# A change to a kernel

A Trainium2 kernel in Tile for eight cores. Each change is traced through the code before it is run; then its result is given, and at the end why.

## The inputs

From the reference program:

~~~python
D_MODEL = 1024
BATCH = 1
SEQ = 512
DEPTH = 1
D_MIX = D_MODEL
HEAD_DIM = 64
D_POOL = D_MIX // 4
D_CONV = D_MIX // 4
D_NSA = D_MIX // 2
N_POOL_GROUPS = 4
POOL_GROUP = D_POOL // N_POOL_GROUPS
POOL_WINDOWS = (2, 4, 8, 16)
CONV_WIDTH = 3
N_HEADS = D_NSA // HEAD_DIM
N_KV = 2
GROUP = N_HEADS // N_KV
D_KV = N_KV * HEAD_DIM
CMP_BLOCK = 32
CMP_STRIDE = 16
CMP_HIDDEN = 128
SLC_BLOCK = 64
N_SELECT = 16
N_LOCAL = 2
WINDOW = 512
Q_BLOCK = 128
N_BUCKETS = 32
MAX_DISTANCE = 128
ALPHA = (2 * DEPTH) ** 0.25
BETA = (8 * DEPTH) ** -0.25
LN_EPS = 1e-5
NEG = -1e30
FORCED = 1e9
PROJ_SIZES = (D_POOL, D_POOL,
              D_CONV, D_CONV, D_CONV, D_CONV,
              D_NSA, D_KV, D_KV, D_KV, D_KV, D_KV, D_KV, 3 * N_HEADS, D_NSA)
D_PROJ = sum(PROJ_SIZES)
kernel_name = 'hymba_pool_conv_nsa_deepnorm'
_drawn_inputs = setup_float32
def setup_float32(seed: int = 0) -> dict:
    key = jax.random.key(0)
    ks = jax.random.split(key, 16)
    f = jnp.float32
    nrm = lambda k, s: jax.random.normal(k, s, f)
    return {
        'x': nrm(ks[0], (BATCH, SEQ, D_MODEL)),
        'w_in': nrm(ks[1], (DEPTH, D_MODEL, D_PROJ)) * D_MODEL ** -0.5,
        'w_out': nrm(ks[2], (DEPTH, D_MIX, D_MODEL)) * (D_MIX ** -0.5 * BETA),
        'pool_w': nrm(ks[3], (DEPTH, N_POOL_GROUPS, POOL_GROUP, POOL_GROUP)) * POOL_GROUP ** -0.5,
        'pool_scale': 1.0 + 0.1 * nrm(ks[4], (DEPTH, D_POOL)),
        'conv_w': nrm(ks[5], (DEPTH, CONV_WIDTH, D_CONV)) * CONV_WIDTH ** -0.5,
        'cmp_pe_k': 0.1 * nrm(ks[6], (DEPTH, CMP_BLOCK, HEAD_DIM)),
        'cmp_w1_k': nrm(ks[7], (DEPTH, CMP_BLOCK * HEAD_DIM, CMP_HIDDEN)) * (CMP_BLOCK * HEAD_DIM) ** -0.5,
        'cmp_w2_k': nrm(ks[8], (DEPTH, CMP_HIDDEN, HEAD_DIM)) * (2.0 * CMP_HIDDEN ** -0.5),
        'cmp_pe_v': 0.1 * nrm(ks[9], (DEPTH, CMP_BLOCK, HEAD_DIM)),
        'cmp_w1_v': nrm(ks[10], (DEPTH, CMP_BLOCK * HEAD_DIM, CMP_HIDDEN)) * (CMP_BLOCK * HEAD_DIM) ** -0.5,
        'cmp_w2_v': nrm(ks[11], (DEPTH, CMP_HIDDEN, HEAD_DIM)) * (2.0 * CMP_HIDDEN ** -0.5),
        'rel_bias': 0.5 * nrm(ks[12], (N_BUCKETS, N_HEADS)),
        'ln_g': 1.0 + 0.02 * nrm(ks[13], (DEPTH, D_MODEL)),
        'ln_b': 0.02 * nrm(ks[14], (DEPTH, D_MODEL)),
    }
def setup_float32(seed=0):
    import zlib
    import numpy as np
    out = dict(_drawn_inputs(seed))
    spreads = {}
    factors = {'pool_scale': 4.648,
     'cmp_pe_k': 25.372,
     'cmp_pe_v': 5.549,
     'rel_bias': 3.026,
     'ln_g': 7.517,
     'ln_b': 7.879}
    for name, (base, spread) in spreads.items():
        noise = np.random.default_rng([zlib.crc32(name.encode()), seed]).standard_normal(out[name].shape)
        drawn = base * np.exp(spread * noise) if base else spread * noise
        out[name] = __import__('jax').numpy.asarray(drawn.astype(out[name].dtype))
    for name, factor in factors.items():
        out[name] = (out[name] * factor).astype(out[name].dtype)
    return out
def setup_inputs():
    return {k: jnp.asarray(v).astype(jnp.bfloat16) for k, v in setup_float32(0).items()}
~~~

## The kernel

This version passes the check below.

~~~python
import math
import ml_dtypes
import numpy as np
import concourse.bass as bass
from concourse import mybir
from concourse.libnrt import (
    PhysicalAddress,
    get_dma_mask_from_physical,
    logical_to_physical_core_id,
)
BF = mybir.dt.bfloat16
F32 = mybir.dt.float32
ACT = mybir.ActivationFunctionType
ALU = mybir.AluOpType
ALPHA = 2.0 ** 0.25
NEG = -1e30
VLEN = 640 + 992
def input_shard_spec():
    all8 = ("core_a", "core_b", "hbm")
    return {
        "pool_w": (None, ("core_a", "core_b"), None, "hbm"),
        "pool_scale": (None, all8),
        "conv_w": (None, None, all8),
        "rel_bias": (None, all8),
        "cmp_w1_k": (None, ("core_b", "hbm"), None),
        "cmp_w1_v": (None, ("core_b", "hbm"), None),
        "cmp_pe_k": (None, ("core_b", "hbm"), None),
        "cmp_pe_v": (None, ("core_b", "hbm"), None),
    }
def _bucket(n):
    n = max(n, 0)
    if n < 16:
        return n
    v = np.float32(np.log(np.float32(n) / np.float32(16.0)))
    large = 16 + int(np.float32(v / np.float32(math.log(8.0))) * np.float32(16))
    return min(large, 31)
def _onehot():
    oh = np.zeros((33, VLEN), np.float32)
    for i in range(640):
        d = 511 - i
        oh[_bucket(d) if d >= 0 else 32, i] = 1.0
    for i in range(992):
        d = i - 511
        oh[_bucket(d) if d >= 0 else 32, 640 + i] = 1.0
    return oh.astype(ml_dtypes.bfloat16)
class Route:
    def __init__(self, arm, rank):
        logical = arm.logical - arm.logical % 8 + rank
        phys = logical_to_physical_core_id(logical, arm.node_id_4, trn_type="TRN2")
        pa = PhysicalAddress.from_phys(phys)
        self.pnc, self.rid = pa.pnc, pa.rid
        self.mask = get_dma_mask_from_physical(arm.pa.phys, phys)
def _engines(mask, taken, n):
    free = [e for e in range(16) if (mask & ~taken) >> e & 1][:n]
    assert len(free) == n
    return sum(1 << e for e in free)
def _sends(arm, items, n):
    taken, out = 0, []
    for rank, src, dst, sem in items:
        r = Route(arm, rank)
        m = _engines(r.mask, taken, n)
        taken |= m
        out.append(bass.RemoteDMATransfer(
            dma_engine_mask=m, srcs=[src],
            dsts=[bass.Dst(dst, rid=r.rid, pnc=r.pnc, write_sem=sem.sem)],
            alu_op=bass.HOSTGEN_ALU_COPY))
    return out
def kernel(tc, ins, outs):
    nc = tc.nc
    x, w_in, w_out, out = ins["x"][0], ins["w_in"][0], ins["w_out"][0], outs[0][0]
    POOL = [mybir.EngineType.Pool]
    onehot_d = nc.inline_tensor(_onehot(), name="onehot_const")
    p = np.arange(128)
    pair_d = nc.inline_tensor((0.25 * (p[:, None] % 32 == p[None, :] % 32)).astype(np.float32), name="pair_const")
    hi = np.float32(ml_dtypes.bfloat16(ALPHA))
    al = np.zeros((64, 32), np.float32)
    al[np.arange(32), np.arange(32)] = hi
    al[np.arange(32) + 32, np.arange(32)] = np.float32(ALPHA) - hi
    alpha_d = nc.inline_tensor(al.astype(ml_dtypes.bfloat16), name="alpha_const")
    band = np.zeros((8, 128, 3, 128), np.float32)
    for c in range(8):
        w = (2, 4, 8, 16)[c // 2]
        d = p[None, :] - p[:, None]
        inside = (d >= 0) & (d < w)
        eye = (d == 0).astype(np.float32)
        band[c, :, 0] = inside / np.minimum(p + 1, w)[None, :] - eye
        band[c, :, 1] = inside / w - eye
        d = d + 128
        band[c, :, 2] = ((d >= 0) & (d < w)) / w
    band_d = nc.inline_tensor((0.5 * band).astype(ml_dtypes.bfloat16), name="band_const")
    vec_d = nc.dram_tensor("bias_vec", [VLEN], BF)
    w_r = w_in.rearrange("(k p) c -> p k c", p=128)
    with (
        tc.sbuf_pool(name="sb", bufs=1) as sb,
        tc.sbuf_pool(name="wk", bufs=8) as wk,
        tc.psum_pool(name="ps", bufs=1) as ps,
        tc.manual_schedule(),
    ):
        def bank(name, shape=(128, 512), dt=F32, tag="bank", bufs=4):
            return ps.tile(list(shape), dt, name=name, tag=tag, bufs=bufs)
        onehot = sb.tile([33, VLEN], BF, name="onehot")
        relb = sb.tile([33, 1], BF, name="relb")
        pe = sb.tile([8, 128], BF, name="pe")
        xs = [sb.tile([128, 1024], BF, name=f"xs{n}") for n in range(4)]
        w1 = sb.tile([128, 8, 128], BF, name="w1")
        w2 = sb.tile([128, 8, 99], BF, name="w2")
        w3 = sb.tile([128, 8, 128], BF, name="w3")
        w4 = sb.tile([128, 8, 128], BF, name="w4")
        def wload(dst, lo, n, off):
            nc.sync.dma_start(out=dst[:, :, lo:lo + n], in_=w_r[:, :, bass.ds(off, n)])
        def xload(eng, n):
            eng.dma_start(out=xs[n][:], in_=x[n * 128:(n + 1) * 128, :])
        nc.vector.memset(relb[:], NEG)
        xload(nc.scalar, 0)
        nc.scalar.dma_start(out=relb[0:32, :], in_=ins["rel_bias"][:, :])
        nc.scalar.dma_start(out=onehot[:], in_=onehot_d[:, :])
        xload(nc.scalar, 1)
        pid_s = nc.sync.partition_id()
        j = pid_s % 4
        g = pid_s // 4
        nz = (j + 3) // 4
        offa = j * 128 + nz * 128 + g * 64 + 2048
        offb = j * 128 + nz * 256 + g * 64 + 2176
        wload(w1, 0, 64, offa)
        wload(w1, 64, 64, offb)
        xload(nc.sync, 2)
        xload(nc.sync, 3)
        ident = sb.tile([128, 128], BF, name="ident")
        flip = sb.tile([128, 128], BF, name="flip")
        valid = sb.tile([128, 4], F32, name="valid")
        zero = sb.tile([128, 512], BF, name="zero")
        warm = sb.tile([128, 1], F32, name="warm")
        fin = sb.tile([128, 2, 8, 256], BF, name="fin")
        nc.vector.memset(warm[:], 0.0)
        nc.vector.memset(ident[:], 1.0)
        nc.vector.memset(flip[:], 1.0)
        nc.vector.memset(valid[:], 1.0)
        nc.vector.memset(zero[:].bitcast(F32), 0.0)
        nc.gpsimd.dma_start(out=pe[:, 0:64], in_=ins["cmp_pe_k"][0])
        nc.gpsimd.dma_start(out=pe[:, 64:128], in_=ins["cmp_pe_v"][0])
        nc.gpsimd.affine_select(out=ident[:], in_=ident[:], pattern=[[1, 128]], compare_op=ALU.is_equal, fill=0.0, base=0, channel_multiplier=-1)
        nc.gpsimd.affine_select(out=flip[:], in_=flip[:], pattern=[[1, 128]], compare_op=ALU.is_equal, fill=0.0, base=-127, channel_multiplier=1)
        nc.gpsimd.affine_select(out=valid[:], in_=valid[:], pattern=[[128, 4]], compare_op=ALU.is_ge, fill=0.0, base=-31, channel_multiplier=1)
        nc.scalar.activation(warm[:], warm[:], ACT.Exp)
        V = sb.tile([128, 4, 2, 65], BF, name="V")
        nc.gpsimd.memset(V[:, :, :, 64:65], 1.0)
        vc = sb.tile([31, 65], BF, name="vc")
        nc.gpsimd.memset(vc[:, 64:65], 1.0)
        half = sb.tile([128, 1], F32, name="half")
        nc.gpsimd.memset(half[:], -0.5)
        eps = sb.tile([128, 2], F32, name="eps")
        nc.gpsimd.memset(eps[:, 0:1], 0.0)
        nc.gpsimd.memset(eps[:, 1:2], 1e-5)
        u = sb.tile([128, 514], BF, name="u")
        nc.gpsimd.memset(u[64:96, 0:2], 0.0)
        junk = bank("junk", tag="o", bufs=2)
        def idle(n, t=junk):
            for _ in range(n):
                nc.tensor.matmul(t[:], lhsT=zero[:, 0:128], rhs=zero[:], start=True, stop=True)
        kvl = sb.tile([128, 512], BF, name="kvl")
        xT = sb.tile([128, 2, 8, 256], BF, name="xT")
        def xturn(n):
            h, c = n // 2, n % 2 * 128
            pa = bank(f"pxa{n}", (128, 5, 128), BF, tag="pt", bufs=2)
            pb = bank(f"pxb{n}", (128, 3, 128), BF)
            for k in range(8):
                to = pa[:, k, :] if k < 5 else pb[:, k - 5, :]
                nc.tensor.transpose(to, xs[n][:, k * 128:(k + 1) * 128], ident[:])
            nc.vector.tensor_copy(xT[:, h, 0:5, c:c + 128], pa[:])
            nc.scalar.copy(xT[:, h, 5:8, c:c + 128], pb[:])
        def proj(w, m, name, h=None, ks=range(8), p=None, **where):
            if p is None:
                p = bank(name, (128, 512) if h is None else (128, 256), **where)
            for k in ks:
                rhs = xT[:, :, k, :] if h is None else xT[:, h, k, :]
                nc.tensor.matmul(p[0:m, :], lhsT=w[:, k, :], rhs=rhs, start=(k == 0), stop=(k == 7))
            return p
        kT = [sb.tile([128, 256], BF, name=f"kT{h}") for h in range(2)]
        vT = [sb.tile([128, 256], BF, name=f"vT{h}") for h in range(2)]
        kvmine = sb.tile([128, 512], BF, name="kvmine")
        hall = sb.tile([128, 4, 62], F32, name="hall")
        yall = sb.tile([128, 2, 8, 32], BF, name="yall")
        idle(5)
        xturn(0)
        seg = VLEN // 4
        pv = bank("pvec")
        for a in range(4):
            nc.tensor.matmul(pv[a * 32:a * 32 + 32, 0:seg], lhsT=relb[:].to_broadcast([33, 32]), rhs=onehot[:, a * seg:(a + 1) * seg], start=True, stop=True)
        vec = sb.tile([128, seg], BF, name="vec")
        nc.scalar.copy(vec[:], pv[:, 0:seg])
        nc.sync.dma_start(out=vec_d[:].rearrange("(a n) -> a n", a=4), in_=vec[0:128:32, :])
        ppe = bank("ppe", (128, 8), BF)
        nc.tensor.transpose(ppe[:], pe[:], ident[0:8, 0:8])
        nc.vector.tensor_copy(kvl[:, 496:504], ppe[:])
        xturn(1)
        every = [kT[0][:], kT[1][:], vT[0][:], vT[1][:], kvl[:], hall[:], yall[:], fin[:]]
        with tc.collective(replica_groups=[list(range(8))], shared_outs=every, sems=9) as cc:
            sc, ska, skb, sv, sh, sya, syb, sfa, sfb = cc.sems
            def send_kv(h):
                for arm in tc.SwitchCoreId(POOL, n=256):
                    me = arm.logical % 8
                    g0, jj = me - me % 4, me % 4
                    if jj == 3:
                        cc.wait_entry_barrier(synchronizes=every[:5])
                        continue
                    items = []
                    for r in range(4):
                        if jj == 0:
                            lo, hi = (256 * h - 8 * r * h, 256 - 8 * r + 232 * h + 8 * r * h)
                            items.append((g0 + r, kvmine[:, lo + 8 * r:hi + 8 * r], kvl[:, lo:hi], sc))
                        elif jj == 1:
                            items.append((g0 + r, kvmine[:, h * 256:h * 256 + 256], kT[h][:], (ska, skb)[h]))
                        else:
                            items.append((g0 + r, kvmine[:, h * 256:h * 256 + 256], vT[h][:], sv))
                    cc.remote_dma_fused(_sends(arm, items, 4))
            p1 = proj(w1, 128, "p1a", 0)
            nc.scalar.copy(kvmine[:, 0:256], p1[:])
            send_kv(0)
            xturn(2)
            xturn(3)
            p1 = proj(w1, 128, "p1b", 1)
            nc.vector.tensor_copy(kvmine[:, 256:512], p1[:])
            send_kv(1)
            cc.wait_inc(ska, 4, acquire=[kT[0][:]])
            cc.wait_inc(skb, 4, acquire=[kT[1][:]])
            cc.wait_inc(sv, 8, acquire=[vT[0][:], vT[1][:]])
            cc.wait_inc(sc, 8, acquire=[kvl[:]])
            wload(w2, 0, 64, pid_s * 64 + 1536)
            wload(w2, 64, 32, pid_s * 32 + 1024)
            wload(w2, 96, 3, pid_s * 3 + 2816)
            tbr = sb.tile([128, 512], BF, name="tbr")
            tbc = sb.tile([31, 512], BF, name="tbc")
            nc.sync.dma_start(out=tbr[:], in_=bass.AP(vec_d, 0, [[1, 128], [1, 512]]))
            nc.sync.dma_start(out=tbc[:], in_=bass.AP(vec_d, 640, [[16, 31], [1, 512]]))
            wc = sb.tile([128, 8, 128], BF, name="wc")
            nc.sync.dma_start(out=wc[0:64], in_=ins["cmp_w1_k"][0].rearrange("(l d) h -> d l h", d=64))
            nc.sync.dma_start(out=wc[64:128], in_=ins["cmp_w1_v"][0].rearrange("(l d) h -> d l h", d=64))
            gate_a = sb.tile([1, 2], BF, name="gate_a")
            nc.sync.dma_start(out=gate_a[:], in_=kvmine[0:1, 256:258])
            wload(w4, 0, 64, (pid_s // 2) * 64)
            wload(w4, 64, 32, pid_s * 32 + 768)
            wload(w4, 96, 32, pid_s * 32 + 512)
            convw = sb.tile([128, 3], BF, name="convw")
            with nc.allow_non_contiguous_dma(reason="96 values"):
                nc.gpsimd.dma_start(out=convw[64:96, :], in_=ins["conv_w"][0].rearrange("k c -> c k"))
            w2c = sb.tile([128, 128], BF, name="w2c")
            nc.gpsimd.dma_start(out=w2c[:, 0:64], in_=ins["cmp_w2_k"][0])
            nc.gpsimd.dma_start(out=w2c[:, 64:128], in_=ins["cmp_w2_v"][0])
            poolw = sb.tile([64, 32], BF, name="poolw")
            nc.gpsimd.dma_start(out=poolw[:], in_=ins["pool_w"][0, 0])
            pscb = sb.tile([64, 32], BF, name="pscb")
            nc.gpsimd.dma_start(out=pscb[:], in_=ins["pool_scale"][:, :].to_broadcast([64, 32]))
            cwf = sb.tile([128, 3], F32, name="cwf")
            nc.gpsimd.tensor_scalar(cwf[64:96, :], convw[64:96, :], 4.0, None, ALU.mult)
            q2 = sb.tile([99, 512], BF, name="q2")
            qd = sb.tile([128, 512], BF, name="qd")
            tb = sb.tile([128, 512], BF, name="tb")
            p20 = proj(w2, 99, "p20", 0)
            ptb = bank("ptb")
            nc.tensor.matmul(ptb[:], lhsT=flip[:], rhs=tbr[:], start=True, stop=True)
            p21 = proj(w2, 99, "p21", 1, ks=range(4), tag="o", bufs=2)
            nc.scalar.mul(q2[:, 0:256], p20[0:99, :], 0.125)
            nc.vector.tensor_copy(qd[64:128, 0:256], q2[0:64, 0:256])
            nc.vector.tensor_copy(tb[:, 256:512], ptb[:, 256:512])
            gate = sb.tile([128, 4, 3], F32, name="gate")
            S, PT, pTs, os_ = {}, {}, {}, {}
            def qk(i):
                w = (i + 1) * 128
                for b in range(2):
                    r = slice(b * 64, b * 64 + 64)
                    S[i, b] = bank(f"s{i}{b}")
                for lo in range(0, w, 256):
                    n = min(256, w - lo)
                    for b in range(2):
                        r = slice(b * 64, b * 64 + 64)
                        nc.tensor.matmul(S[i, b][:, lo:lo + n], lhsT=(q2, qd)[b][r, i * 128:w], rhs=kT[lo // 256][r, 0:n], start=True, stop=True)
            def softmax_one(i, b):
                w = (i + 1) * 128
                e = wk.tile([128, 512], F32, name="e")
                nm = wk.tile([128, 1], F32, name="nm")
                nc.vector.tensor_tensor_reduce(e[:, 0:w], S[i, b][:, 0:w], tb[:, 384 - i * 128:512], -1.0, 3e38, ALU.add, ALU.min, nm[:])
                PT[i, b] = wk.tile([128, 512], BF, name="pr")
                nc.scalar.activation(PT[i, b][:, 0:w], e[:, 0:w], ACT.Exp, bias=nm[:], scale=-1.0)
            def softmax(i):
                for b in range(2):
                    softmax_one(i, b)
            def transposes(i, tag="pt", bufs=2):
                pts = []
                for b in range(2):
                    pts.append(bank(f"pt{i}{b}", (128, 512), BF, tag=tag, bufs=bufs))
                    for k in range(i + 1):
                        ks = slice(k * 128, (k + 1) * 128)
                        nc.tensor.transpose(pts[b][:, ks], PT[i, b][:, ks], ident[:])
                    pTs[i, b] = wk.tile([128, 512], BF, name=f"pT{b}")
                return pts
            def pcopy(i, pts, b, dve=None):
                w = (i + 1) * 128
                if b == 0 if dve is None else dve:
                    nc.vector.tensor_copy(pTs[i, b][:, 0:w], pts[b][:, 0:w])
                else:
                    nc.scalar.copy(pTs[i, b][:, 0:w], pts[b][:, 0:w])
            def oview(ch):
                return os_[ch][:, 0:390].rearrange("p (i b d) -> p i b d", i=2, b=3)
            def values(i):
                o = oview(i // 2)
                for b in range(2):
                    for k in range(i + 1):
                        nc.tensor.matmul(o[:, i % 2, b + 1, :], lhsT=pTs[i, b][:, k * 128:(k + 1) * 128], rhs=V[:, k, b, :], start=(k == 0), stop=(k == i))
            def values_c(i):
                ch = i // 2
                if ch not in os_:
                    os_[ch] = bank(f"o{ch}", tag="o", bufs=2)
                nc.tensor.matmul(oview(ch)[:, i % 2, 0, :], lhsT=p1T[:, i * 128:(i + 1) * 128], rhs=vc[:], start=True, stop=True)
            def inverse(ch):
                wgt = wk.tile([128, 2, 3], F32, name="wgt")
                nc.vector.reciprocal(wgt[:], oview(ch)[:, :, :, 64])
                return wgt
            def gated(ch, wgt):
                nc.vector.tensor_tensor(wgt[:], wgt[:], gate[:, 2 * ch:2 * ch + 2, :], ALU.mult)
            def weigh(ch, wgt):
                o = oview(ch)
                on = wk.tile([128, 2, 3, 64], BF, name="on")
                nc.vector.tensor_tensor(on[:], o[:, :, :, 0:64], wgt[:].unsqueeze(3).to_broadcast([128, 2, 3, 64]), ALU.mult)
                return on
            def turn(ch, on):
                oT = bank(f"oT{ch}", (64, 256), tag="pt", bufs=2)
                for i in range(2):
                    for b in range(3):
                        nc.tensor.matmul(oT[:, i * 128:(i + 1) * 128], lhsT=on[:, i, b, :], rhs=ident[:], start=(b == 0), stop=(b == 2))
                return oT
            yT = sb.tile([128, 512], BF, name="yT")
            qk(0)
            proj(w2, 99, "p21", 1, ks=range(4, 8), p=p21)
            softmax(0)
            nc.scalar.mul(q2[:, 256:512], p21[0:99, :], 0.125)
            qk(1)
            nc.vector.tensor_copy(tb[:, 0:256], ptb[:, 0:256])
            softmax(1)
            nc.vector.tensor_copy(qd[64:128, 256:512], q2[0:64, 256:512])
            hk = bank("hk", (128, 64))
            hv = bank("hv", (128, 64))
            for l in range(8):
                for h, b in ((hk, 0), (hv, 64)):
                    nc.tensor.matmul(h[:, 0:32], lhsT=wc[b:b + 64, l, :], rhs=kvl[b:b + 64, l:l + 497:16], start=(l == 0), stop=(l == 7))
            part = sb.tile([128, 2, 31], F32, name="part")
            for b, h in enumerate((hk, hv)):
                nc.vector.tensor_scalar(part[:, b, :], h[:, 0:31], h[:, 31:32], None, ALU.add)
            pts = transposes(0)
            pcopy(0, pts, 0, False)
            pcopy(0, pts, 1, False)
            qk(2)
            qk(3)
            for arm in tc.SwitchCoreId(POOL, n=256):
                me = arm.logical % 8
                g0, jj = me - me % 4, me % 4
                src = part[:].rearrange("p b n -> p (b n)")
                cc.remote_dma_fused(_sends(arm, [(g0 + r, src, hall[:, jj, :], sh) for r in range(4)], 4))
            cc.wait_inc(sh, 16, acquire=[hall[:]])
            nc.gpsimd.tensor_tensor(poolw[:], poolw[:], pscb[:], ALU.mult)
            wload(w3, 0, 64, pid_s * 64 + 2840)
            gate_b = sb.tile([1, 2], F32, name="gate_b")
            nc.sync.dma_start(out=gate_b[:], in_=part[0:1, 0, 0:2])
            wload(w3, 64, 32, pid_s * 32 + 256)
            wload(w3, 96, 32, pid_s * 32 + 1280)
            bandt = sb.tile([128, 3, 128], BF, name="bandt")
            nc.sync.dma_start(out=bandt[:], in_=band_d[bass.ds(pid_s, 1)].rearrange("a p k t -> p (a k) t"))
            xr = sb.tile([64, 2, 1024], BF, name="xr")
            x_h = x.rearrange("(h t) c -> t h c", h=2)
            for d in range(2):
                nc.sync.dma_start(out=xr[d * 32:d * 32 + 32], in_=x_h[bass.ds(pid_s * 32, 32)])
            wo = sb.tile([128, 8, 1024], BF, name="wo")
            for q in range(4):
                rs = slice(q * 2, q * 2 + 2)
                nc.sync.dma_start(out=wo[0:64, rs], in_=w_out[512 + q * 128:640 + q * 128].rearrange("(r p) c -> p r c", p=64))
                nc.sync.dma_start(out=wo[64:96, rs], in_=w_out[q * 64:q * 64 + 64].rearrange("(r p) c -> p r c", p=32))
                nc.sync.dma_start(out=wo[96:128, rs], in_=w_out[256 + q * 64:320 + q * 64].rearrange("(r p) c -> p r c", p=32))
            gb = sb.tile([128, 2, 256], BF, name="gb")
            for v, name in enumerate(("ln_g", "ln_b")):
                for q in range(4):
                    nc.sync.dma_start(out=gb[q * 32:q * 32 + 32, v, :], in_=ins[name][:, q * 256:(q + 1) * 256].to_broadcast([32, 256]))
            pairt = sb.tile([128, 128], F32, name="pairt")
            nc.gpsimd.dma_start(out=pairt[:], in_=pair_d[:, :])
            alpha = sb.tile([64, 32], BF, name="alpha")
            nc.gpsimd.dma_start(out=alpha[:], in_=alpha_d[:, :])
            softmax(2)
            pvtg = bank("pvt", (128, 1024), BF, tag="o", bufs=2)
            pvt = pvtg[:, 0:512].rearrange("p (k c) -> p k c", k=4)
            pg = pvtg[:, 512:544].bitcast(F32).rearrange("p (i c) -> p i c", i=4)[:, :, 0:3]
            for i in range(4):
                nc.tensor.matmul(pg[:, i, :], lhsT=q2[96:99, i * 128:(i + 1) * 128], rhs=ident[96:99, 96:99], start=True, stop=True)
            for k in range(4):
                nc.tensor.transpose(pvt[:, k, :], vT[k // 2][:, k % 2 * 128:k % 2 * 128 + 128], ident[:])
            pt1 = transposes(1)
            softmax_one(3, 0)
            p4 = proj(w4, 128, "p4", tag="o", bufs=2)
            hz = sb.tile([128, 62], F32, name="hz")
            nc.vector.tensor_reduce(hz[:], hall[:].rearrange("p j f -> p f j"), mybir.AxisListType.X, ALU.add)
            ht = sb.tile([128, 62], F32, name="ht")
            nc.scalar.activation(ht[:], hz[:], ACT.Tanh, scale=0.5)
            nc.scalar.activation(gate[:], pg, ACT.Tanh, scale=4.0)
            nc.gpsimd.tensor_scalar(gate[:], gate[:], 1.0, None, ALU.add)
            nc.gpsimd.tensor_tensor(gate[:, :, 0], gate[:, :, 0], valid[:], ALU.mult)
            softmax_one(3, 1)
            pcopy(1, pt1, 1)
            hs = sb.tile([128, 62], BF, name="hs")
            nc.vector.scalar_tensor_tensor(hs[:], ht[:], 1.0, hz[:], ALU.add, ALU.mult)
            nc.vector.tensor_copy(V[:, :, :, 0:64], pvt.rearrange("p k (b d) -> p k b d", b=2))
            pcopy(1, pt1, 0)
            pkv = bank("pkv", (128, 256))
            nc.tensor.matmul(pkv[0:64, 0:31], lhsT=w2c[:, 0:64], rhs=hs[:, 0:31], start=True, stop=True)
            nc.tensor.matmul(pkv[0:31, 64:128], lhsT=hs[:, 31:62], rhs=w2c[:, 64:128], start=True, stop=True)
            pv4 = sb.tile([128, 512], BF, name="pv4")
            nc.scalar.copy(pv4[:], p4[:])
            kcT = sb.tile([64, 31], BF, name="kcT")
            nc.vector.tensor_scalar(kcT[:], pkv[0:64, 0:31], 0.5, None, ALU.mult)
            nc.vector.tensor_scalar(vc[:, 0:64], pkv[0:31, 64:128], 0.5, None, ALU.mult)
            s1 = bank("s1", (128, 4, 32))
            for i in range(4):
                nc.tensor.matmul(s1[:, i, 0:31], lhsT=tbc[:, i * 128:(i + 1) * 128], rhs=flip[0:31, 97:128], start=(i == 0), stop=False)
            for i in range(4):
                nc.tensor.matmul(s1[:, i, 0:31], lhsT=q2[0:64, i * 128:(i + 1) * 128], rhs=kcT[:], start=False, stop=(i == 3))
            pt2 = transposes(2)
            for i in range(4):
                nc.tensor.matmul(pkv[:, 128 + i * 32:160 + i * 32], lhsT=pv4[0:64, i * 128:(i + 1) * 128], rhs=poolw[:], start=True, stop=True)
            m1 = sb.tile([128, 4], F32, name="m1")
            nc.vector.tensor_reduce(m1[:], s1[:, :, 0:31], mybir.AxisListType.X, ALU.max)
            e1 = sb.tile([128, 4, 31], F32, name="e1")
            nc.vector.tensor_tensor(e1[:], s1[:, :, 0:31], m1[:].unsqueeze(2).to_broadcast([128, 4, 31]), ALU.subtract)
            pr1 = sb.tile([128, 4, 31], BF, name="pr1")
            nc.scalar.activation(pr1[:], e1[:], ACT.Exp)
            vw = sb.tile([128, 128], BF, name="vw")
            nc.scalar.copy(vw[:], pkv[:, 128:256])
            pcopy(2, pt2, 0)
            pcopy(2, pt2, 1)
            nc.vector.tensor_tensor(u[64:96, 2:514], pv4[64:96, :], q2[64:96, :], ALU.mult)
            yv = sb.tile([128, 512], BF, name="yv")
            cv = sb.tile([128, 512], F32, name="cv")
            cb = sb.tile([128, 512], F32, name="cb")
            nc.scalar.mul(cv[64:96, :], u[64:96, 0:512], cwf[64:96, 0:1])
            nc.gpsimd.tensor_scalar(cb[96:128, :], u[64:96, 1:513], cwf[64:96, 1:2], None, ALU.mult)
            p3a = proj(w3, 128, "p3a", 0, ks=range(4))
            p3b = bank("p3b", (128, 256))
            pt3 = transposes(3, "bank", 4)
            pcopy(3, pt3, 0)
            pcopy(3, pt3, 1)
            pp1 = bank("pp1", (31, 512), BF, tag="pt", bufs=2)
            for i in range(4):
                nc.tensor.transpose(pp1[:, i * 128:(i + 1) * 128], pr1[:, i, :], ident[:])
            p1T = sb.tile([31, 512], BF, name="p1T")
            nc.vector.tensor_copy(p1T[:], pp1[:])
            nc.vector.scalar_tensor_tensor(cv[96:128, :], u[64:96, 2:514], cwf[64:96, 2:3], cv[64:96, :], ALU.mult, ALU.add)
            for lo in (0, 256):
                nc.gpsimd.tensor_tensor(cb[96:128, lo:lo + 256], cv[96:128, lo:lo + 256], cb[96:128, lo:lo + 256], ALU.add)
                nc.gpsimd.tensor_tensor(yv[96:128, lo:lo + 256], cb[96:128, lo:lo + 256], pv4[96:128, lo:lo + 256], ALU.mult)
            pp = bank("pp", tag="pt", bufs=2)
            for i in range(4):
                blk = slice(i * 128, (i + 1) * 128)
                nc.tensor.matmul(pp[64:96, blk], lhsT=vw[:, i * 32:i * 32 + 32], rhs=bandt[:, min(i, 1), :], start=True, stop=(i == 0))
                if i:
                    nc.tensor.matmul(pp[64:96, blk], lhsT=vw[:, i * 32 - 32:i * 32], rhs=bandt[:, 2, :], start=False, stop=True)
            nc.scalar.copy(yv[64:96, :], pp[64:96, :])
            proj(w3, 128, "p3a", 0, ks=range(4, 8), p=p3a)
            zth = sb.tile([128, 512], BF, name="zth")
            zs = sb.tile([128, 512], BF, name="zs")
            blks = [slice(ch * 256, (ch + 1) * 256) for ch in range(2)]
            def half_tanh(ch, p):
                nc.scalar.activation(zth[:, blks[ch]], p[:], ACT.Tanh, scale=0.5)
            def silu(ch, p):
                blk = blks[ch]
                nc.vector.scalar_tensor_tensor(zs[:, blk], zth[:, blk], 1.0, p[:], ALU.add, ALU.mult)
            def join(ch, oT):
                blk = blks[ch]
                nc.scalar.mul(yv[0:64, blk], oT[:], 0.25)
                nc.vector.tensor_tensor(yT[:, blk], yv[:, blk], zs[:, blk], ALU.mult)
            for i in range(4):
                values_c(i)
            for i in range(4):
                values(i)
            proj(w3, 128, "p3b", 1, p=p3b)
            half_tanh(0, p3a)
            half_tanh(1, p3b)
            wgt0 = inverse(0)
            silu(0, p3a)
            gated(0, wgt0)
            wgt1 = inverse(1)
            on0 = weigh(0, wgt0)
            gated(1, wgt1)
            on1 = weigh(1, wgt1)
            oT0 = turn(0, on0)
            join(0, oT0)
            silu(1, p3b)
            oT1 = turn(1, on1)
            join(1, oT1)
            pys = []
            for ch in range(2):
                pys.append(bank(f"py{ch}", (128, 256), tag="o", bufs=2))
                for q in range(4):
                    nc.tensor.matmul(pys[ch][q * 32:q * 32 + 32, :], lhsT=alpha[:], rhs=xr[:, ch, q * 256:(q + 1) * 256], start=True, stop=False)
            for ch, sem in ((0, sya), (1, syb)):
                inc = cc.remote_dma_broadcast_einops(yall[:, ch], yT[:, ch * 256:(ch + 1) * 256].rearrange("p (s f) -> p s f", s=8), remote_sem=sem, rearrange="R p S f -> S p R f")
                cc.wait_inc(sem, inc, acquire=[yall[:, ch]])
            for ch in range(2):
                for r in range(8):
                    for q in range(4):
                        nc.tensor.matmul(pys[ch][q * 32:q * 32 + 32, :], lhsT=yall[:, ch, r, :], rhs=wo[:, r, q * 256:(q + 1) * 256], start=False, stop=(r == 7))
            psts, mus, rstds, bss, rgs = [], [], [], [], []
            def spread(ch):
                bss.append(sb.tile([128, 6], F32, name=f"bs{ch}"))
                nc.vector.bn_stats(bss[ch][:], pys[ch][:])
            def gather(ch):
                st = sb.tile([128, 2], F32, name=f"st{ch}")
                nc.vector.bn_aggr(st[:], bss[ch][:])
                nc.vector.scalar_tensor_tensor(st[:, 1:2], st[:, 0:1], st[:, 0:1], st[:, 1:2], ALU.mult, ALU.add)
                psts.append(bank(f"pst{ch}", (128, 2)))
                nc.tensor.matmul(psts[ch][:], lhsT=pairt[:], rhs=st[:], start=True, stop=True)
            def centre(ch):
                mu = sb.tile([128, 2], F32, name=f"mu{ch}")
                nc.vector.tensor_tensor(mu[:], psts[ch][:], eps[:], ALU.add)
                var = sb.tile([128, 1], F32, name=f"var{ch}")
                nc.vector.scalar_tensor_tensor(var[:], mu[:, 0:1], mu[:, 0:1], mu[:, 1:2], ALU.mult, ALU.subtract, reverse1=True)
                rstds.append(sb.tile([128, 1], F32, name=f"rstd{ch}"))
                nc.gpsimd.tensor_tensor(rstds[ch][:], var[:], half[:], ALU.pow)
                mus.append(mu)
            def shift(ch):
                mu = mus[ch]
                rgs.append(sb.tile([128, 256], F32, name=f"rg{ch}"))
                nc.vector.scalar_tensor_tensor(rgs[ch][:], pys[ch][:], mu[:, 0:1], gb[:, 0, :], ALU.subtract, ALU.mult)
            spread(0)
            gather(0)
            spread(1)
            centre(0)
            gather(1)
            for ch in range(2):
                if ch:
                    centre(1)
                shift(ch)
                rs = fin[:, ch, 0, :]
                nc.vector.scalar_tensor_tensor(rs, rgs[ch][:], rstds[ch][:], gb[:, 1, :], ALU.mult, ALU.add)
                sem = (sfa, sfb)[ch]
                for arm in tc.SwitchCoreId(POOL, n=256):
                    me = arm.logical % 8
                    if me == 0:
                        cc.wait_inc(sem, 56, acquire=[fin[:, ch]])
                    else:
                        cc.remote_dma_fused(_sends(arm, [(0, rs, fin[:, ch, me, :], sem)], 8))
        out_r = out.rearrange("(c r t) (q f) -> c q t r f", c=2, t=32, q=4)
        for arm in tc.SwitchCoreId([mybir.EngineType.SP, mybir.EngineType.Activation], n=256):
            if arm.logical % 8 == 0:
                for ch in range(2):
                    for q in range(4):
                        (nc.sync, nc.scalar)[q % 2].dma_start(out=out_r[ch, q], in_=fin[q * 32:q * 32 + 32, ch])
~~~

## The check

Each version is built for the chip and then run in the instruction-level simulator with its race detector on. The run must end, and the outputs must be finite and agree with the reference within bounds. A version can fail by a data race, a semaphore race, a deadlock, NaN or inf, wrong values, a read of memory that it has not written, or a refusal by the build. The simulator fills memory that was never written with NaN and refuses most reads of bytes that still belong to an earlier tile. Tile gives a tile its slot at its first write; tiles of one tag take their slots in the order in which the code first writes them, while other ready work may be reordered; a deadlock over slots is found when the kernel is built. The race detector takes semaphore waits and drains, with what follows from them, as order. Queue order serves between TensorE's matmuls and transposes, except in the row-tile case below; on another engine it does not order a compute instruction's write after an earlier compute instruction's read, whatever the distance. It also counts as data races, when nothing orders them, two engines on one PSUM bank and 32-partition quadrant, reads included; two matmuls from different row tiles of one tiling mode into one bank and quadrant; and two Pool instructions in which different Q7 cores both read or both write the same 16 partitions, the cores being counted from each operand's start partition. A wait on an engine's compute instruction covers its earlier compute instructions. Most reads of SBUF or PSUM bytes last written under another tensor's name are refused, padding included.

## Change 1, to the kernel above

~~~diff
--- before.py
+++ after.py
@@ -232,14 +232,17 @@
             tbc = sb.tile([31, 512], BF, name="tbc")
             nc.sync.dma_start(out=tbr[:], in_=bass.AP(vec_d, 0, [[1, 128], [1, 512]]))
             nc.sync.dma_start(out=tbc[:], in_=bass.AP(vec_d, 640, [[16, 31], [1, 512]]))
+            wload(w4, 0, 64, (pid_s // 2) * 64)
+            wload(w4, 64, 32, pid_s * 32 + 768)
+            gate_a = sb.tile([1, 2], BF, name="gate_a")
+            nc.sync.dma_start(out=gate_a[:], in_=kvmine[0:1, 256:258])
+            wload(w4, 96, 32, pid_s * 32 + 512)
             wc = sb.tile([128, 8, 128], BF, name="wc")
             nc.sync.dma_start(out=wc[0:64], in_=ins["cmp_w1_k"][0].rearrange("(l d) h -> d l h", d=64))
             nc.sync.dma_start(out=wc[64:128], in_=ins["cmp_w1_v"][0].rearrange("(l d) h -> d l h", d=64))
-            gate_a = sb.tile([1, 2], BF, name="gate_a")
-            nc.sync.dma_start(out=gate_a[:], in_=kvmine[0:1, 256:258])
-            wload(w4, 0, 64, (pid_s // 2) * 64)
-            wload(w4, 64, 32, pid_s * 32 + 768)
-            wload(w4, 96, 32, pid_s * 32 + 512)
+            wload(w3, 0, 64, pid_s * 64 + 2840)
+            wload(w3, 64, 32, pid_s * 32 + 256)
+            wload(w3, 96, 32, pid_s * 32 + 1280)
             convw = sb.tile([128, 3], BF, name="convw")
             with nc.allow_non_contiguous_dma(reason="96 values"):
                 nc.gpsimd.dma_start(out=convw[64:96, :], in_=ins["conv_w"][0].rearrange("k c -> c k"))
@@ -337,19 +340,22 @@
             nc.vector.tensor_copy(tb[:, 0:256], ptb[:, 0:256])
             softmax(1)
             nc.vector.tensor_copy(qd[64:128, 256:512], q2[0:64, 256:512])
-            hk = bank("hk", (128, 64))
-            hv = bank("hv", (128, 64))
+            pts = transposes(0)
+            pcopy(0, pts, 0, False)
+            pcopy(0, pts, 1, False)
+            p4 = proj(w4, 128, "p4", ks=range(1), tag="o", bufs=2)
+            qk(2)
+            qk(3)
+            softmax_one(2, 0)
+            hk = bank("hk", (128, 64), tag="pt", bufs=2)
+            hv = bank("hv", (128, 64), tag="pt", bufs=2)
             for l in range(8):
                 for h, b in ((hk, 0), (hv, 64)):
                     nc.tensor.matmul(h[:, 0:32], lhsT=wc[b:b + 64, l, :], rhs=kvl[b:b + 64, l:l + 497:16], start=(l == 0), stop=(l == 7))
             part = sb.tile([128, 2, 31], F32, name="part")
             for b, h in enumerate((hk, hv)):
                 nc.vector.tensor_scalar(part[:, b, :], h[:, 0:31], h[:, 31:32], None, ALU.add)
-            pts = transposes(0)
-            pcopy(0, pts, 0, False)
-            pcopy(0, pts, 1, False)
-            qk(2)
-            qk(3)
+            proj(w4, 128, "p4", ks=range(1, 8), p=p4)
             for arm in tc.SwitchCoreId(POOL, n=256):
                 me = arm.logical % 8
                 g0, jj = me - me % 4, me % 4
@@ -357,11 +363,8 @@
                 cc.remote_dma_fused(_sends(arm, [(g0 + r, src, hall[:, jj, :], sh) for r in range(4)], 4))
             cc.wait_inc(sh, 16, acquire=[hall[:]])
             nc.gpsimd.tensor_tensor(poolw[:], poolw[:], pscb[:], ALU.mult)
-            wload(w3, 0, 64, pid_s * 64 + 2840)
             gate_b = sb.tile([1, 2], F32, name="gate_b")
             nc.sync.dma_start(out=gate_b[:], in_=part[0:1, 0, 0:2])
-            wload(w3, 64, 32, pid_s * 32 + 256)
-            wload(w3, 96, 32, pid_s * 32 + 1280)
             bandt = sb.tile([128, 3, 128], BF, name="bandt")
             nc.sync.dma_start(out=bandt[:], in_=band_d[bass.ds(pid_s, 1)].rearrange("a p k t -> p (a k) t"))
             xr = sb.tile([64, 2, 1024], BF, name="xr")
@@ -382,7 +385,7 @@
             nc.gpsimd.dma_start(out=pairt[:], in_=pair_d[:, :])
             alpha = sb.tile([64, 32], BF, name="alpha")
             nc.gpsimd.dma_start(out=alpha[:], in_=alpha_d[:, :])
-            softmax(2)
+            softmax_one(2, 1)
             pvtg = bank("pvt", (128, 1024), BF, tag="o", bufs=2)
             pvt = pvtg[:, 0:512].rearrange("p (k c) -> p k c", k=4)
             pg = pvtg[:, 512:544].bitcast(F32).rearrange("p (i c) -> p i c", i=4)[:, :, 0:3]
@@ -392,31 +395,33 @@
                 nc.tensor.transpose(pvt[:, k, :], vT[k // 2][:, k % 2 * 128:k % 2 * 128 + 128], ident[:])
             pt1 = transposes(1)
             softmax_one(3, 0)
-            p4 = proj(w4, 128, "p4", tag="o", bufs=2)
             hz = sb.tile([128, 62], F32, name="hz")
             nc.vector.tensor_reduce(hz[:], hall[:].rearrange("p j f -> p f j"), mybir.AxisListType.X, ALU.add)
             ht = sb.tile([128, 62], F32, name="ht")
             nc.scalar.activation(ht[:], hz[:], ACT.Tanh, scale=0.5)
             nc.scalar.activation(gate[:], pg, ACT.Tanh, scale=4.0)
+            pv4 = sb.tile([128, 512], BF, name="pv4")
+            nc.scalar.copy(pv4[:], p4[:])
             nc.gpsimd.tensor_scalar(gate[:], gate[:], 1.0, None, ALU.add)
             nc.gpsimd.tensor_tensor(gate[:, :, 0], gate[:, :, 0], valid[:], ALU.mult)
             softmax_one(3, 1)
             pcopy(1, pt1, 1)
             hs = sb.tile([128, 62], BF, name="hs")
             nc.vector.scalar_tensor_tensor(hs[:], ht[:], 1.0, hz[:], ALU.add, ALU.mult)
-            nc.vector.tensor_copy(V[:, :, :, 0:64], pvt.rearrange("p k (b d) -> p k b d", b=2))
-            pcopy(1, pt1, 0)
+            nc.vector.tensor_tensor(u[64:96, 2:514], pv4[64:96, :], q2[64:96, :], ALU.mult)
+            p3a = proj(w3, 128, "p3a", 0, ks=range(4))
             pkv = bank("pkv", (128, 256))
             nc.tensor.matmul(pkv[0:64, 0:31], lhsT=w2c[:, 0:64], rhs=hs[:, 0:31], start=True, stop=True)
             nc.tensor.matmul(pkv[0:31, 64:128], lhsT=hs[:, 31:62], rhs=w2c[:, 64:128], start=True, stop=True)
-            pv4 = sb.tile([128, 512], BF, name="pv4")
-            nc.scalar.copy(pv4[:], p4[:])
             kcT = sb.tile([64, 31], BF, name="kcT")
             nc.vector.tensor_scalar(kcT[:], pkv[0:64, 0:31], 0.5, None, ALU.mult)
             nc.vector.tensor_scalar(vc[:, 0:64], pkv[0:31, 64:128], 0.5, None, ALU.mult)
+            nc.vector.tensor_copy(V[:, :, :, 0:64], pvt.rearrange("p k (b d) -> p k b d", b=2))
+            pcopy(1, pt1, 0)
             s1 = bank("s1", (128, 4, 32))
             for i in range(4):
                 nc.tensor.matmul(s1[:, i, 0:31], lhsT=tbc[:, i * 128:(i + 1) * 128], rhs=flip[0:31, 97:128], start=(i == 0), stop=False)
+            proj(w3, 128, "p3a", 0, ks=range(4, 8), p=p3a)
             for i in range(4):
                 nc.tensor.matmul(s1[:, i, 0:31], lhsT=q2[0:64, i * 128:(i + 1) * 128], rhs=kcT[:], start=False, stop=(i == 3))
             pt2 = transposes(2)
@@ -432,14 +437,12 @@
             nc.scalar.copy(vw[:], pkv[:, 128:256])
             pcopy(2, pt2, 0)
             pcopy(2, pt2, 1)
-            nc.vector.tensor_tensor(u[64:96, 2:514], pv4[64:96, :], q2[64:96, :], ALU.mult)
             yv = sb.tile([128, 512], BF, name="yv")
             cv = sb.tile([128, 512], F32, name="cv")
             cb = sb.tile([128, 512], F32, name="cb")
             nc.scalar.mul(cv[64:96, :], u[64:96, 0:512], cwf[64:96, 0:1])
             nc.gpsimd.tensor_scalar(cb[96:128, :], u[64:96, 1:513], cwf[64:96, 1:2], None, ALU.mult)
-            p3a = proj(w3, 128, "p3a", 0, ks=range(4))
-            p3b = bank("p3b", (128, 256))
+            p3b = proj(w3, 128, "p3b", 1, ks=range(4))
             pt3 = transposes(3, "bank", 4)
             pcopy(3, pt3, 0)
             pcopy(3, pt3, 1)
@@ -459,7 +462,7 @@
                 if i:
                     nc.tensor.matmul(pp[64:96, blk], lhsT=vw[:, i * 32 - 32:i * 32], rhs=bandt[:, 2, :], start=False, stop=True)
             nc.scalar.copy(yv[64:96, :], pp[64:96, :])
-            proj(w3, 128, "p3a", 0, ks=range(4, 8), p=p3a)
+            proj(w3, 128, "p3b", 1, ks=range(4, 8), p=p3b)
             zth = sb.tile([128, 512], BF, name="zth")
             zs = sb.tile([128, 512], BF, name="zs")
             blks = [slice(ch * 256, (ch + 1) * 256) for ch in range(2)]
@@ -476,7 +479,6 @@
                 values_c(i)
             for i in range(4):
                 values(i)
-            proj(w3, 128, "p3b", 1, p=p3b)
             half_tanh(0, p3a)
             half_tanh(1, p3b)
             wgt0 = inverse(0)
~~~

### Trace

1. Hunks in order.
- SP loads: the three `w4` loads move ahead of `wc`, with `gate_a` between the second and third. The three `w3` loads move up after `wc`.
- Front of attention: `transposes(0)` with its copies moves up; `p4` (tag "o") starts with `ks=range(1)`; `qk(2)`, `qk(3)` and `softmax_one(2, 0)` precede `hk`/`hv`, which move from tag "bank" to "pt". The rest of `p4` follows `part`.
- The `w3` loads around `gate_b` go.
- `softmax(2)` becomes `softmax_one(2, 1)`.
- Middle: the old whole `p4` goes; the `pv4` copy moves before the gate's Pool work; `u` moves up; `p3a` k 0..3 comes before `pkv`, and k 4..7 between the two groups of `s1`; the `V` copy and `pcopy(1, pt1, 0)` follow `vc`.
- Tail: `u` and `p3a` leave their old places; `p3b` runs as k 0..3 before `transposes(3)` and k 4..7 after `pp`; the last whole `p3b` goes.

2. Loads. Are any bytes read before being loaded? `w4` is filled as 0..63, 64..95, 96..127 and is first read by `p4` k=0. `w3` is filled as 0..63, 64..95, 96..127 and is first read by `p3a`. Each tile has its own sb slot, so an earlier load meets no old reader. `pid_s` exists already.
`gate_a` reads `kvmine[0:1, 256:258]`, written by `nc.vector.tensor_copy(kvmine[:, 256:512], p1[:])`. That needs only `w1` and `x`, both loaded earlier, so SP stalls there for a finite time. `gate_b` waits for `part`, whose inputs `wc` and `kvl` do not depend on any load behind `gate_b`. Loads close.

3. Tag "o", two slots. First writes: junk, p21, p4, pvt, o0, o1, py0, py1. p4 takes junk's slot (junk is never read). pvt takes p21's, freed by `nc.scalar.mul(q2[:, 256:512], p21...)`. o0 and o1 need p4 freed by the `pv4` copy and pvt freed by the `gate` activation and the `V` copy. All of these precede `values_c` in the code and wait on nothing from it. py0 and py1 follow `weigh`, as before. No cycle in this tag.

4. Tag "pt", two slots. First writes after the x turns: pt00, pt01, hk, hv, pt10, pt11, pt20, pt21, pp1, pp, oT0, oT1.
- hk and hv need both ScalarE copies of `pcopy(0, ..., False)`. These stand on ScalarE after exp(0), the q2 multiply and exp(1), whose inputs come from `qk(0)`, p21 and `qk(1)`, all earlier on TensorE.
- pt10 and pt11 need the two `part` additions. VectorE reaches them after `softmax_one(2, 0)`, which needs s20 from `qk(2)`, issued before hk.
- pt20 and pt21 together need both copies of pt1. `pcopy(1, pt1, 0)` is now behind kcT, vc and V on VectorE. kcT waits for pkv, ahead of `transposes(2)` on TensorE; V waits for pvt, earlier still. The other is the ScalarE copy.
- pp1 and pp need `pcopy(2)`, which needs pt2 and what stands ahead of it on VectorE (m1, e1) and on ScalarE (pr1, vw), none of which waits for pp1 or pp. Closed.

5. Tag "bank", four slots. From p20 on: p20, ptb, s00, s01, s10, s11, s20, s21, s30, s31, p3a, pkv, s1, p3b, pt30, pt31, pst0, pst1.
- p20, ptb, s00 and s01 fill four. s10 takes p20's after the q2 multiply. s11 and s20 follow softmax(0). s21 follows `nc.vector.tensor_copy(tb[:, 0:256], ptb[:, 0:256])`. s30 and s31 follow softmax(1), which VectorE reaches without needing s30.
- Full with s20..s31: p3a needs softmax (2,0), pkv (2,1), s1 (3,0), p3b (3,1). All four VectorE reads precede `hs`. `softmax_one(2, 1)` and (3,0) precede hz; (3,1) follows hz, which waits for hall but not for p3a.
- p3a and p3b stay until silu. pt30 and pt31 must therefore take the slots of pkv and s1: pkv is freed by the `vw` copy, s1 by m1 and e1. `vw` follows pr1 on ScalarE and needs the four pooling matmuls, which TensorE issues before p3b. None waits for pt30.
- pst0 and pst1 have the pt3 slots after `pcopy(3)`. No deadlock over slots.

6. Cross-core cycle? The send of `part` now waits behind softmax(2,0), p4 k=0 and the w4 loads on each core. None of these reads `hall` or `yall`. `cc.wait_inc(sh, 16, acquire=[hall[:]])` still gets four sends of the same form, and the semaphores and SwitchCoreId bodies are untouched. No semaphore count changes.

7. Accumulation. p4 is split at k=1: k=0 has start=True, k=1..7 have start=False, stop at 7. Between them come matmuls in the banks of s20..s31, hk and hv. Does one of their starts clear p4's written bits? The Trainium skill's PSUM page limits the clear to the 2 KiB bank of the output, and each live tile has its own bank. The same closes p3a (pkv and s1 between) and p3b (pt3, pp1, pp between). Every k 0..7 occurs once in p4, p3a and p3b, and the two proj calls use the same `w` and h. Sums are unchanged.

8. Row tiles and readers. hk uses rows 0..63 and hv rows 64..127, in two separate "pt" banks. Each bank's earlier tenant was read by ScalarE before reuse, so the older transposes are finished. S[2,0] and S[2,1] are likewise two banks. In pvtg, `gate` on ScalarE and `V` on VectorE read one bank; Tile tracks same-bank pairs of two engines inside one tensor and serialises them, and moving V later keeps ScalarE's read first. pkv is read by kcT and vc, then written by the pooling matmuls: the same tensor, so the wait is generated.

9. Moved reads. `pv4` is fully written by `nc.scalar.copy(pv4[:], p4[:])`, after p4 k=7 on TensorE. Could that copy block ScalarE on something behind it? p4 ends before pg and `transposes(1)`, so no. `u` reads `pv4[64:96]` and `q2[64:96]`: both SBUF inputs start in quadrant 2, the same operation as before. `u[64:96, 2:514]` is written before the cv multiply and the Pool product that read it; columns 0..1 come from the memset.
VectorE now waits in `u` for pv4 before kcT. On ScalarE, pv4 stands after ht and gate, which need hz and pg; hz is earlier on VectorE. No cycle.

10. Attention operands. `softmax_one(2, 0)` reads tb columns 128..511: 256..511 were copied early and 0..255 before softmax(1). `qk(2)` with b=1 uses `qd[64:128, 256:384]`, written by the VectorE copy above it. `vc` and `V` are complete before `values_c` and `values`. wk tags e, nm and pr have eight uses in eight slots, so the reordering reuses none.

11. Weighing. No new operand form, no growth in memory, no changed semaphore. The riskiest new access is the first write of pt30 with p3a and p3b both holding banks; it closes with `nc.scalar.copy(vw[:], pkv[:, 128:256])` and the e1 subtraction, which free two banks before it. Next is hk in tag "pt", closed by the two ScalarE copies of pt0. The forecast is a pass.

Verdict before the run: it passes the check (chance of passing: 91 in 100).

### Result

The version passed the check.

## Why change 1 passed

A near version deadlocked:

~~~text
concourse.bass_interp.DeadlockException: Deadlock detected!
Tile hv_886 (needed by I-888, InstMatmult from kernel.py::354) is waiting for a slot of tag 'bank' of pool 'ps' (bufs=4); all of that tag's slots are held by hk_885, s21_869, s30_874, s31_875.
If the tiles on a line above must be live at the same time, raise bufs= for their tag or give some of them another tag.
Core 0, ins I-889, InstMatmult from kernel.py::354 deadlocked waiting for instruction I-888, InstMatmult from kernel.py::354 to start in instruction I-889
Core 0, ins I-890, InstMatmult from kernel.py::354 deadlocked waiting for instruction I-889, InstMatmult from kernel.py::354 to start in instruction I-890
[cut]
~~~

From that version to this one:

~~~diff
--- before.py
+++ after.py
@@ -348,6 +348,6 @@
             qk(3)
             softmax_one(2, 0)
-            hk = bank("hk", (128, 64))
-            hv = bank("hv", (128, 64))
+            hk = bank("hk", (128, 64), tag="pt", bufs=2)
+            hv = bank("hv", (128, 64), tag="pt", bufs=2)
             for l in range(8):
                 for h, b in ((hk, 0), (hv, 64)):
~~~

The fragile place is the first write of `hv`. The change issues `qk(2)`, `qk(3)` and only `softmax_one(2, 0)` before `hk` and `hv`. S[2,0], S[2,1], S[3,0] and S[3,1] then fill the four slots of tag "bank", and that one reduction frees one slot.

In the near version `hk` took it and `hv` waited; the message lists `hk_885, s21_869, s30_874, s31_875` as holders. `s21` is freed by the VectorE read in `softmax_one(2, 1)`, which the code places after the `part` additions. One of those additions reads `hv`, so VectorE waits for `hv` and `hv` waits for VectorE. The message names the holders; the VectorE half of the cycle comes from the code.

Here `bank("hk", (128, 64), tag="pt", bufs=2)` and its twin take the slots of the two `transposes(0)` tiles. Both `pcopy(0, pts, ..., False)` calls free them on ScalarE, behind work that never needs `hv`. For its slots `transposes(1)` then waits only for the `part` additions, which can run. In the kernel before the change, `hk` and `hv` were written before `qk(2)`, so the four score tiles did not yet hold the banks.

The deciding rule is Tile's slot rule together with the engine order that `tc.manual_schedule()` fixes: a slot stays held until its tile's last reader has run, so a tile waits for ever if the reader that would free its slot stands, on one engine, behind a reader of that same tile.

On a chip. No chip run of this version is shown, and a pass in the simulator leaves that open.

The trace in hindsight. The forecast was right. Step 4 decided it: for their slots `hk` and `hv` need only the two ScalarE copies, and the next two "pt" tiles need only the `part` additions. Step 5 rightly leaves `hk` and `hv` out of "bank" and finds all four S reads ahead of `hs`. Recounted: "bank" and "pt" orders, eight uses of `e`, `nm` and `pr`, four sends for `sh`. Step 11 ranks `pt30` above `hk`, while the near run failed at `hv`; the closing line it gives for `hk` is right. The pass settles the slot doubt at the build and the cross-core doubt for the simulator.

To carry over. When score matmuls are moved ahead of other tiles of the same four-slot tag, count how many of their readers stand before those tiles' own readers on VectorE. Each tile that finds no freed slot can be given an earlier place, as in the kernel before the change, or another tag whose tenants are released by work not waiting on it.
